# A change to a kernel

A Trainium2 kernel in raw Bass. Each change is traced through the code before it is run; then its result is given, and at the end why.

## The inputs

From the reference program:

~~~python
D_MODEL = 1024
BATCH = 1
SEQ = 256
DEPTH = 1
HEAD_DIM = 64
HEADS_PER_GROUP = 4
ATTN_GROUPS = ((128, 1), (512, 4), (2048, 16))
N_ATTN_HEADS = HEADS_PER_GROUP * len(ATTN_GROUPS)
ATTN_WIDTH = N_ATTN_HEADS * HEAD_DIM
KEYS_PER_QUERY = ATTN_GROUPS[0][0] // ATTN_GROUPS[0][1] + 1
MAX_WINDOW = max(w for w, _ in ATTN_GROUPS)
Q_BLOCK = 128
NEG_INF = -1e30
CONV_CH = 512
CONV_WIDTH = 31
N_BRANCHES = 2
IN_COLS = 2 * CONV_CH + 3 * ATTN_WIDTH + N_BRANCHES * D_MODEL
REL_BUCKETS = 32
REL_MAX_DISTANCE = 2048
PEER_HEADS = 8
PEER_N_KEYS = 128
PEER_N_EXPERTS = PEER_N_KEYS * PEER_N_KEYS
PEER_KEY_DIM = 256
PEER_TOPK = 16
TOKEN_CHUNK = 128
EPS = 1e-6
kernel_name = "hybrid_conv_dilattn_peer_block"
_drawn_inputs = setup_inputs
def setup_inputs(seed: int = 0) -> dict:
    key = jax.random.key(seed)
    ks = jax.random.split(key, 20)
    f32 = jnp.float32
    nrm = lambda k, shape, s: jax.random.normal(k, shape, f32) * s
    L, D = DEPTH, D_MODEL
    return {
        "x": nrm(ks[0], (BATCH, SEQ, D), 1.0),
        "w_in": nrm(ks[1], (L, D, IN_COLS), D ** -0.5),
        "conv_b_glu": nrm(ks[2], (L, 2 * CONV_CH), 0.02),
        "conv_dw_w": nrm(ks[3], (L, CONV_WIDTH, 1, CONV_CH), CONV_WIDTH ** -0.5),
        "conv_dw_b": nrm(ks[4], (L, CONV_CH), 0.02),
        "conv_ln_g": 1.0 + nrm(ks[5], (L, CONV_CH), 0.02),
        "conv_ln_b": nrm(ks[6], (L, CONV_CH), 0.02),
        "conv_w_proj": nrm(ks[7], (L, CONV_CH, D), CONV_CH ** -0.5),
        "conv_b_proj": nrm(ks[8], (L, D), 0.02),
        "q_norm_g": 1.0 + nrm(ks[9], (L, HEAD_DIM), 0.02),
        "k_norm_g": 1.0 + nrm(ks[10], (L, HEAD_DIM), 0.02),
        "rel_bias": nrm(ks[11], (REL_BUCKETS, N_ATTN_HEADS), 0.5),
        "attn_w_proj": nrm(ks[12], (L, ATTN_WIDTH, D), ATTN_WIDTH ** -0.5),
        "mix_w_out": nrm(ks[13], (L, D, D), D ** -0.5),
        "norm1_g": 1.0 + nrm(ks[14], (L, D), 0.02),
        "norm2_g": 1.0 + nrm(ks[15], (L, D), 0.02),
        "peer_w_q": nrm(ks[16], (L, D, PEER_HEADS * PEER_KEY_DIM), D ** -0.5),
        "peer_sub_keys": nrm(ks[17], (L, PEER_HEADS, 2, PEER_N_KEYS, PEER_KEY_DIM // 2), (PEER_KEY_DIM // 2) ** -0.5),
        "peer_u": nrm(ks[18], (L, PEER_N_EXPERTS, D), D ** -0.5),
        "peer_v": nrm(ks[19], (L, PEER_N_EXPERTS, D), 0.5),
    }
def setup_inputs(seed=0):
    import zlib
    import numpy as np
    out = dict(_drawn_inputs(seed))
    spreads = {}
    factors = {'q_norm_g': 5.217, 'k_norm_g': 6.511}
    for name, (base, spread) in spreads.items():
        noise = np.random.default_rng([zlib.crc32(name.encode()), seed]).standard_normal(out[name].shape)
        drawn = base * np.exp(spread * noise) if base else spread * noise
        out[name] = __import__('jax').numpy.asarray(drawn.astype(out[name].dtype))
    for name, factor in factors.items():
        out[name] = (out[name] * factor).astype(out[name].dtype)
    return out
~~~

## The kernel

This version passes the check below. Parts that the changes do not touch are left out, as marked.

~~~python
from contextlib import ExitStack
import numpy as np
import concourse.bass as bass
from concourse import mybir
F32 = mybir.dt.float32
F32R = mybir.dt.float32r
U32 = mybir.dt.uint32
F16 = mybir.dt.float16
ALU = mybir.AluOpType
ACT = mybir.ActivationFunctionType
AX = mybir.AxisListType
P = 128
D = 1024
T = 256
KB = D // P
TC = T // P
CONV_CH, TAPS = 512, 31
CB = CONV_CH // P
HEADS, HD = 12, 64
# ... lines 20 to 26 left out
EPS = 1e-6
NEG = -1e30
LOWEST = -3.0e38
BW = 384
T_GLU, T_QK, T_V, T_GATE = 0, 8, 20, 26
T_ATT, T_CONV, T_MIX, T_WQ = 42, 48, 52, 60
N_FRONT = 76
N_U = N_V = NK
RING = 4
LEAD = 3
CHUNK_STEPS = PH // 2 + 9
TOP_TILES = 48
EXP_TILE = 52
PICK_TILE = 60
HALF = NK // 2
GATE_SCALE = 2.0 ** 15
WARM_UP = 27
G_SHARED = N_FRONT + HALF + LEAD
TOK = 8
PAIR = 2
GROUPS_N = T // TOK
BIAS_AT = {6: (0, 1, 2)}
QSS_AT, KSS_AT, KB_AT = 16, 20, 22
SCORES_AT = {24: (0, 1), 25: (2, 3), 26: (4, 5), 27: (6, 7), 28: (8, 9), 30: (10, 11)}
WEIGHTS_AT = 32
# ... lines 52 to 64 stand in the diff
        if n < T_QK:
            order.append((("glu", n), n))
            if n == 2:
                order.append((("ssq1",), None))
        elif n < T_V:
            order.append((("qk", n - T_QK), n))
        elif n < T_GATE:
            order.append((("v", (n - T_V) // 2) if (n - T_V) % 2 else None, n))
        else:
            order.append((("gate", n - T_GATE), n))
        order += [(("bias", h), None) for h in BIAS_AT.get(n, ())]
        if n == QSS_AT:
            order.append((("qss",), None))
        if n == KSS_AT:
            order.append((("kss",), None))
        if KB_AT <= n < KB_AT + AB // 2:
            order.append((("kb", n - KB_AT), None))
# ... lines 82 to 87 stand in the diff
        for u in range(AB * b, AB * b + AB):
            if u % 8 == 7 and u != AB * b + AB - 1:
# ... lines 90 to 97 stand in the diff
    for u in range(HALVES):
        order.append((("wq", u), T_WQ + u))
        if u == 1:
            order.append((("ssq2",), None))
    return order
ORDER = jobs_in_order()
STEP_OF_JOB = {job: i + 1 for i, (job, _) in enumerate(ORDER) if job}
STEP_OF_TILE = {tile: i + 1 for i, (_, tile) in enumerate(ORDER) if tile is not None}
FRONT_STEPS = len(ORDER)
N_SC = 2 * HALVES // 4
JOBS = [job for job, _ in ORDER if job] + [("sc", j) for j in range(N_SC)]
_first_pT, _mix = JOBS.index(("pT", 0)), JOBS.index(("mix", 0))
BANK_OF = {job: i % 6 if i < _first_pT else (i - _mix + 6) % 8 if i < _mix else 4 + (i - _mix + 2) % 4
           for i, job in enumerate(JOBS)}
BY_DVE = ("glu", "kb", "score", "lnsum", "o", "conv", "attn", "mix", "wq")
def freed_by_dve(job):
    return job[0] in BY_DVE or (job[0] == "pT" and job[1] % 2 == 1)
FREED = {}
_n = {True: 0, False: 0}
for _job in JOBS:
    _n[freed_by_dve(_job)] += 1
    FREED[_job] = _n[freed_by_dve(_job)]
PAIRS = [(0, 2), (1, 3), (4, 6), (5, 7), (8, 10), (9, 11)]
C_N1, C_N2, C_GLU, C_DW, C_DWB = 0, 8, 16, 24, 24 + CB * TAPS
C_LNG = C_DWB + CB
C_LNB = C_LNG + CB
C_BP = C_LNB + CB
C_QG = C_BP + KB
C_KG = C_QG + 1
N_COLS = C_KG + 1
def hybrid_block(nc, x_t, front, cols, rel_bias, onehot, sub_keys, u_tiles, v_tiles, out):
    bias_row = nc.dram_tensor("bias_row", (HEADS, BW), F32, kind="Internal").ap()
    toeplitz = nc.dram_tensor("toeplitz", (HEADS, P * BW), F32, kind="Internal").ap()
    with ExitStack() as ctx:
# ... lines 132 to 135 left out
        bank = [ctx.enter_context(nc.psum_tensor(f"bank{i}", [P, 512], F32)) for i in range(8)]
# ... lines 137 to 146 left out
        ones = tmp("ones", [P, P])
        prm = tmp("prm", [P, N_COLS])
# ... lines 149 to 153 left out
        sq = tmp("sq", [P, KB, T])
        rs = tmp("rs", [P, 2, 512])
        u_pad = tmp("u_pad", [P, CB, TAPS - 1 + T])
        sig = tmp("sig", [P, CB, T])
        acc = tmp("acc", [P, CB, T])
# ... lines 159 to 161 left out
        bias = tmp("bias", [P, HEADS, T])
        prob = tmp("prob", [P, HEADS * BW])
        pT = tmp("pT", [P, 4, 3, P])
        rounded = tmp("rounded", [P, 2 * CB + 2 * AB, T], F32R)
        cu_hi, cu_lo = rounded[:, 0:CB, :], rounded[:, CB:2 * CB, :]
        o_hi, o_lo = rounded[:, 2 * CB:2 * CB + AB, :], rounded[:, 2 * CB + AB:, :]
# ... lines 168 to 184 left out
        rk = rs[0:HEADS, 1, 0:T]
# ... lines 186 to 188 left out
        S = part(112, 16).rearrange("p (u n) -> p u n", n=NK)
# ... lines 190 to 213 left out
        square_run, acc_pairs = sem("square_run"), sem("acc_pairs")
        hi_ready = sem("hi_ready")
        lo_ready = [sem(f"lo_ready{i}") for i in range(RING)]
        pe_step = sem("pe_step")
        act_evac, dve_evac = sem("act_evac"), sem("dve_evac")
# ... lines 219 to 228 left out
        centred, centred_sq, ln_out, silu, cu_h, cu_l, biased = [sem(s) for s in (
            "centred", "centred_sq", "ln_out", "silu", "cu_h", "cu_l", "biased")]
        gates_ready = sem("gates_ready")
        attn_gated, merged, m_hi = sem("attn_gated"), sem("merged"), sem("m_hi")
        chain = sem("chain")
# ... lines 234 to 245 left out
        def freed(eng, job):
            wait(eng, dve_evac if freed_by_dve(job) else act_evac, FREED[job])
        def job_done(eng, job):
            eng.wait_ge(pe_step, STEP_OF_JOB[job])
# ... lines 250 to 259 left out
        def split_hi(act_e, base, it, j):
            s = slot_of(base, j)
            wait_raw(act_e, base, it, j)
            if not (isinstance(it, int) and base + 4 * it + j < RING):
                wait(act_e, pe_step, step_of(base - 4, it, j))
            act_e.copy(hi[:, s, :], raw[:, s, :]).then_inc(hi_ready, 1)
# ... lines 266 to 278 left out
        def whole(k, round_):
            return sq[:, k, :] if round_ else bank[6][:, T:2 * T] if k % 2 else bank[7][:, 0:T]
        def copy_pT(eng, copy, h):
            job_done(eng, ("pT", h))
            if h >= 4:
                job_done(eng, ("o", (h - 4) // 2))
            copy(pT[:, h % 4, :, :], bank[BANK_OF[("pT", h)]][:, 0:3 * P].rearrange("p (a n) -> p a n", a=3))\
                .then_inc(dve_evac if freed_by_dve(("pT", h)) else act_evac, 1)
# ... lines 287 to 290 left out
        def _(sp):
# ... lines 292 to 297 left out
            for g in range(N_FRONT):
                load(front[g], g, 0, 0)
                if g == 2:
                    sp.dma_start(prm[:, KB:N_COLS], cols[:, KB:N_COLS]).then_inc(prm_in, 16)
# ... lines 302 to 304 left out
                if g == 11:
                    freed(sp, ("bias", GROUPS - 1))
# ... lines 307 to 311 left out
                if 13 <= g < 13 + HEADS // 2:
                    h = slice(2 * (g - 13), 2 * (g - 13) + 2)
                    sp.dma_start(toeplitz[h, :].rearrange("h (p w) -> p h w", w=BW),
                                 bias_row[h, :].unsqueeze(0).broadcast_to([P, 2, BW])).then_inc(bias_out, 16)
                if g == 20:
                    sp.wait_ge(bias_out, 16 * (HEADS // 2))
                if 20 <= g < 20 + HEADS // 2:
                    for h in (2 * (g - 20), 2 * (g - 20) + 1):
                        sp.dma_start(bias[:, h, :], toeplitz[h, P - 1:P - 1 + P * (BW - 1)].rearrange(
                            "(p w) -> p w", w=BW - 1)[:, 0:T]).then_inc(bias_in, 16)
                if g == T_MIX:
                    freed(sp, ("score", 11))
# ... lines 324 to 336 left out
        def _(pool):
            pool.memset(relx[BUCKETS:BUCKETS + 1, :], NEG).then_inc(const, 1)
            pool.wait_ge(const, 1)
            pool.memset(ones[:, :], 1.0).then_inc(const, 1)
            pool.memset(ident[:, :], 0.0).then_inc(const, 1)
            pool.memset(u_pad[:, :, 0:TAPS - 1], 0.0).then_inc(const, 1)
# ... lines 343 to 364 left out
                            split_lo(pool, base, it, j)
        @block.scalar
        def _(a):
            def split_norm(k, round_):
                a.wait_ge(normed, KB * round_ + k + 1)
                a.copy(nrm_hi[:, k, :], whole(k, round_)).then_inc(nhi, 1)
            def bias_rows(h):
                job_done(a, ("bias", h))
                a.copy(p3[0:HEADS, h, :], bank[BANK_OF[("bias", h)]][0:HEADS, 0:BW]).then_inc(act_evac, 1)
            a.dma_start(prm[:, C_N1:C_N1 + KB], cols[:, C_N1:C_N1 + KB]).then_inc(gain_in, 16)
            a.preload_act_table(ACT.Sqrt)
            a.wait_ge(gain_in, 16)
            for k in range(XG_ACT):
                if k % 4 == 0:
                    a.wait_ge(x_in[k // 4], 16)
                a.activation(xg_hi[:, k, :], resid[:, k, :], ACT.Copy, scale=prm[:, C_N1 + k:C_N1 + k + 1])\
                 .then_inc(xhi, 1)
            split_hi(a, 0, 0, 0)
            split_hi(a, 1, 0, 0)
            a.activation(sq[:, 0:4, :], resid[:, 0:4, :], ACT.Square).then_inc(squared, 1)
            split_hi(a, 2, 0, 0)
            for i in range(2):
                a.activation(bank[6 + i][:, :].rearrange("p (k t) -> p k t", t=T), resid[:, 4 + 2 * i:6 + 2 * i, :],
# ... lines 388 to 398 stand in the diff
                w = P * (c + 1)
                a.wait_ge(score_max, s + 1)
                for h in PAIRS[pair]:
                    pr = p3[:, h, c * P:c * P + w]
                    col = c * HEADS + h
                    a.activation(pr, pr, ACT.Exp, bias=negm[:, col:col + 1],
                                 accum_out=lsum[:, col:col + 1]).then_inc(exps, 1)
            def evac_front(n):
                if n < T_QK:
                    if n % 2 == 0:
                        b = n // 2
                        freed(a, ("glu", n))
                        a.activation(sig[:, b, :], sig[:, b, :], ACT.Sigmoid,
                                     bias=prm[:, C_GLU + CB + b:C_GLU + CB + b + 1]).then_inc(sig_ready, 1)
                elif n < T_V:
                    i = n - T_QK
                    job_done(a, ("qk", i))
                    b = bank[BANK_OF[("qk", i)]][:, 0:T]
                    if i == KB:
                        job_done(a, ("qss",))
                    elif i == 0:
                        a.wait_ge(nhi, KB)
                        a.wait_ge(nlo, KB)
                    a.activation(sq[:, i % KB, :], b, ACT.Square).then_inc(qk_sq, 1)
                    a.copy(qk[:, i, :], b).then_inc(act_evac, 1)
                elif n >= T_GATE:
                    i = n - T_GATE
                    job_done(a, ("gate", i))
                    a.copy(gsig[:, i, :], bank[BANK_OF[("gate", i)]][:, 0:T]).then_inc(act_evac, 1)
                if T_V <= n < T_GATE and (n - T_V) % 2:
                    i = (n - T_V) // 2
                    job_done(a, ("v", i))
                    a.copy(v[:, :, T * i:T * (i + 1)], bank[BANK_OF[("v", i)]][:, :].rearrange(
                        "p (c n) -> p c n", c=TC)).then_inc(act_evac, 1)
                for h in BIAS_AT.get(n, ()):
                    bias_rows(h)
                if n == QSS_AT:
                    job_done(a, ("qss",))
                    a.activation(rq[:, :], bank[BANK_OF[("qss",)]][:, 0:TC * HEADS], ACT.Sqrt, bias=HD * EPS)\
                     .then_inc(act_evac, 1)
                if n == KSS_AT:
                    job_done(a, ("kss",))
                    a.activation(rk, bank[BANK_OF[("kss",)]][0:HEADS, 0:T], ACT.Sqrt, bias=EPS, scale=1.0 / HD)\
                     .then_inc(act_evac, 1)
            def copy_o(b):
# ... lines 444 to 450 stand in the diff
                        split_norm(k, 0)
                if n == LNSUM_AT + 2:
                    job_done(a, ("kss",))
                    a.wait_ge(centred, 1)
                    a.activation(sq[:, 0:CB, :], u_pad[:, :, 0:T], ACT.Square).then_inc(centred_sq, 1)
                evac_front(n)
                for i in SCORES_AT.get(n - 2, ()):
                    exp_of(i)
                if n == WEIGHTS_AT:
                    a.wait_ge(exps, TC * HEADS)
                    a.activation(lnl[:, :], lsum[:, :], ACT.Ln).then_inc(lns, 1)
# ... lines 462 to 473 stand in the diff
                 .then_inc(gates_ready, 1)
            for n in range(T_ATT, T_CONV):
                if n == T_ATT:
                    gate_sigmoid(2)
                split_hi(a, n + LEAD, 0, 0)
# ... lines 479 to 498 stand in the diff
                if b % 2 == 0:
                    split_hi(a, T_CONV + b // 2 + LEAD, 0, 0)
                a.wait_ge(merged, b + 1)
                a.copy(nrm_hi[:, b, :], bank[BANK_OF[("conv", b)]][:, 0:T]).then_inc(m_hi, 1)
            for b in range(KB):
                split_hi(a, T_MIX + b + LEAD, 0, 0)
                freed(a, ("mix", b))
                a.activation(xg_hi[:, b, :], resid[:, b, :], ACT.Copy, scale=prm[:, C_N2 + b:C_N2 + b + 1])\
                 .then_inc(xhi, 1)
                a.activation(sq[:, b, :] if b else bank[0][:, 0:T], resid[:, b, :], ACT.Square).then_inc(squared, 1)
            for u in range(HALVES):
                split_hi(a, T_WQ + u + LEAD, 0, 0)
                if u == RS2_AT:
                    job_done(a, ("ssq2",))
                    a.activation(rs[:, 0, 0:T], bank[BANK_OF[("ssq2",)]][:, 0:T], ACT.Sqrt, bias=EPS, scale=1.0 / D)\
                     .then_inc(act_evac, 1)
                if 4 <= u < 4 + KB:
                    split_norm(u - 4, 1)
            for j in range(N_SC):
                a.wait_ge(sc_ready, j + 1)
                a.copy(S[:, 4 * j:4 * j + 4, :], bank[BANK_OF[("sc", j)]][:, :].rearrange(
                    "p (u n) -> p u n", n=NK)).then_inc(act_evac, 1)
# ... lines 521 to 523 left out
            a.preload_act_table(ACT.Gelu)
            with a.Fori(0, EXP_TILE // RING) as it:
                for j in range(RING):
                    split_hi(a, U0 + LEAD, it, j)
# ... lines 528 to 530 left out
            a.preload_act_table(ACT.Gelu)
            with a.Fori(EXP_TILE // RING, HALF // RING) as it:
                for j in range(RING):
                    split_hi(a, U0 + LEAD, it, j)
# ... lines 535 to 547 left out
            def key_round(it, first=False, last=False):
                for j in range(RING):
# ... lines 550 to 556 left out
                    split_hi(a, U0 + HALF + LEAD, it, j)
# ... lines 558 to 563 left out
            for half in range(2):
# ... lines 565 to 567 left out
                with a.Fori(0, HALF // RING - 1) as it:
                    for j in range(RING):
                        a_split(HALF * half + 1, it, j)
                        split_hi(a, V0 + HALF * half + LEAD, it, j)
                for j in range(RING):
                    if j < RING - 1:
                        a_split(HALF * (half + 1) - RING + 1, 0, j)
                    if half == 0 or j == 0:
                        split_hi(a, V0 + HALF * (half + 1) - RING + LEAD, 0, j)
# ... lines 577 to 581 left out
        def _(dve):
            links = [0]
            def link(ins):
                links[0] += 1
                ins.then_inc(chain, 1)
                dve.wait_ge(chain, links[0])
# ... lines 588 to 590 left out
            def normalise(gain, round_, ks):
# ... lines 592 to 595 left out
                inv = rs[:, 0, 0:T] if round_ else bank[6][:, 0:T]
                for k in ks:
# ... lines 598 to 600 left out
                    dve.scalar_tensor_tensor(out=whole(k, round_), in0=resid[:, k, :],
                                             scalar=prm[:, gain + k:gain + k + 1],
                                             in1=inv, op0=ALU.mult, op1=ALU.mult).then_inc(normed, 1)
# ... lines 604 to 606 left out
            def x_lo(k):
                dve.wait_ge(xhi, k + 1)
                i, gain = k % KB, (C_N1, C_N2)[k // KB] + k % KB
                dve.scalar_tensor_tensor(out=xg_lo[:, i, :], in0=resid[:, i, :], scalar=prm[:, gain:gain + 1],
                                         in1=xg_hi[:, i, :].bitcast(F32), op0=ALU.mult, op1=ALU.subtract)\
# ... lines 612 to 617 left out
            for k in range(XG_ACT, KB):
                dve.tensor_scalar(xg_hi[:, k, :], resid[:, k, :], prm[:, C_N1 + k:C_N1 + k + 1], None, ALU.mult)\
# ... lines 620 to 623 left out
            for i in range(2):
                part_ = bank[6 + i][:, :].rearrange("p (k t) -> p k t", t=T)
                dve.wait_ge(squared, 2 + i)
                dve.tensor_tensor(part_ if i else sq[:, 0:2, :], sq[:, 2 * i:2 * i + 2, :], part_, ALU.add)\
# ... lines 628 to 630 left out
            dve.tensor_tensor(sq[:, 0:2, :], sq[:, 0:2, :], part_, ALU.add).then_inc(pair_sums, 1)
            dve.wait_ge(prm_in, 16)
            dve.tensor_tensor(gains[:, :], prm[:, C_QG:C_QG + 1], prm[:, C_KG:C_KG + 1], ALU.mult).then_inc(gains_ready, 1)
            freed(dve, ("ssq1",))
            dve.reciprocal(rs[:, 0, 0:T], rs[:, 0, 0:T]).then_inc(rs_ready, 1)
            dve.wait_ge(rs_ready, 1)
            dve.tensor_copy(bank[6][:, 0:T], rs[:, 0, 0:T]).then_inc(rs_ready, 1)
            def times_rs(n, to):
                job_done(dve, ("glu", n))
                dve.tensor_tensor(to, bank[BANK_OF[("glu", n)]][:, 0:T], rs[:, 0, 0:T], ALU.mult).then_inc(dve_evac, 1)
            def glu(b):
                value = bank[BANK_OF[("glu", 2 * b + 1)]][:, 0:T]
                job_done(dve, ("glu", 2 * b + 1))
                dve.tensor_tensor(value, value, rs[:, 0, 0:T], ALU.mult).then_inc(value_scaled, 1)
                dve.wait_ge(value_scaled, b + 1)
                dve.wait_ge(sig_ready, b + 1)
                dve.scalar_tensor_tensor(out=u_pad[:, b, TAPS - 1:], in0=value, scalar=prm[:, C_GLU + b:C_GLU + b + 1],
                                         in1=sig[:, b, :], op0=ALU.add, op1=ALU.mult).then_inc(dve_evac, 1)
            def conv_tap(w):
                for b in range(CB):
                    src = u_pad[:, b, w:w + T]
                    wt = prm[:, C_DW + b * TAPS + w:C_DW + b * TAPS + w + 1]
                    part_sum = bank[6 + b // 2][:, (b % 2) * T:(b % 2 + 1) * T]
                    if w == 0:
                        dve.wait_ge(const, 4)
                        freed(dve, ("glu", 2 * b + 1))
                        dve.tensor_scalar(part_sum, src, wt, prm[:, C_DWB + b:C_DWB + b + 1], ALU.mult, ALU.add)\
                           .then_inc(tap, 1)
                    else:
                        dve.wait_ge(tap, CB * (w - 1) + b + 1)
                        dve.scalar_tensor_tensor(out=acc[:, b, :] if w == TAPS - 1 else part_sum, in0=src, scalar=wt,
                                                 in1=part_sum, op0=ALU.mult, op1=ALU.add).then_inc(tap, 1)
            def k_norm(i):
                two = qk[:, AB + 2 * i:AB + 2 * i + 2, :].rearrange("p a t -> p (a t)")
                job_done(dve, ("kb", i))
                if i == 0:
                    dve.wait_ge(gains_ready, 1)
                dve.scalar_tensor_tensor(out=two, in0=two, scalar=gains[:, 0:1], in1=bank[BANK_OF[("kb", i)]][:, :],
                                         op0=ALU.mult, op1=ALU.mult).then_inc(dve_evac, 1)
            def score(s):
# ... lines 671 to 673 left out
                job_done(dve, ("score", s))
                for r, h in enumerate(PAIRS[pair]):
                    col = c * HEADS + h
                    ins = dve.scalar_tensor_tensor(out=p3[:, h, c * P:c * P + w],
                                                   in0=bank[BANK_OF[("score", s)]][:, r * w:(r + 1) * w],
                                                   scalar=rq[:, col:col + 1], in1=bias[:, h, T - w:T],
                                                   op0=ALU.mult, op1=ALU.add)
                    ins.then_inc(dve_evac if r else biased, 1)
                freed(dve, ("score", s))
# ... lines 683 to 685 left out
            def group_weights():
                dve.wait_ge(lns, 1)
                link(dve.tensor_tensor(lse[:, :], lnl[:, :], negm[:, :], ALU.subtract))
                lse4 = lse[:, :].rearrange("p (c g s) -> p c s g", c=TC, g=GROUPS)
                for c in range(TC):
                    link(dve.tensor_reduce(gmax[:, c * SLOTS:(c + 1) * SLOTS], lse4[:, c], AX.X, ALU.max))
                for c in range(TC):
                    l3 = lse[:, c * HEADS:(c + 1) * HEADS].rearrange("p (g s) -> p g s", g=GROUPS)
                    m3 = gmax[:, c * SLOTS:(c + 1) * SLOTS].unsqueeze(1).broadcast_to([P, GROUPS, SLOTS])
                    dve.tensor_tensor(l3, l3, m3, ALU.subtract).then_inc(wexp, 1)
            def group_factors():
                dve.wait_ge(lns, 2)
                ew4 = ew[:, :].rearrange("p (c g s) -> p c s g", c=TC, g=GROUPS)
                for c in range(TC):
                    link(dve.tensor_reduce(gsum[:, c * SLOTS:(c + 1) * SLOTS], ew4[:, c], AX.X, ALU.add))
                for c in range(TC):
                    z3 = zz[:, c * HEADS:(c + 1) * HEADS].rearrange("p (g s) -> p g s", g=GROUPS)
                    l3 = lsum[:, c * HEADS:(c + 1) * HEADS].rearrange("p (g s) -> p g s", g=GROUPS)
                    g3 = gsum[:, c * SLOTS:(c + 1) * SLOTS].unsqueeze(1).broadcast_to([P, GROUPS, SLOTS])
                    link(dve.tensor_tensor(z3, l3, g3, ALU.mult))
                link(dve.reciprocal(fac[:, :], zz[:, :]))
                link(dve.tensor_tensor(fac[:, :], fac[:, :], ew[:, :], ALU.mult))
            def scale_probs(h):
                for c in range(TC):
                    pr = p3[:, h, c * P:(c + 1) * P + c * P]
                    col = c * HEADS + h
                    dve.tensor_scalar(pr, pr, fac[:, col:col + 1], None, ALU.mult).then_inc(scaled, 1)
            def low_o(b):
                dve.wait_ge(o_hi_ready, b + 1)
                dve.tensor_tensor(o_lo[:, b, :], bank[BANK_OF[("o", b)]][:, 0:T], o_hi[:, b, :].bitcast(F32),
# ... lines 716 to 722 left out
            for n in range(T_ATT):
# ... lines 724 to 727 left out
                if n < T_QK:
# ... lines 729 to 732 left out
                for w_ in TAPS_AT.get(n, ()):
                    conv_tap(w_)
                if n == T_QK - 1:
                    dve.wait_ge(const, 8)
                    dve.tensor_copy(ksel[:, :, :].rearrange("p b (r d) -> p b r d", r=2),
                                    ident[0:HEADS, 0:HEADS].rearrange("p (b r) -> p b r", r=2).unsqueeze(3)
                                    .broadcast_to([HEADS, AB, 2, HD])).then_inc(rk_ready, 1)
                if n == QSS_AT + 1:
                    freed(dve, ("qss",))
                    dve.reciprocal(rq[:, :], rq[:, :]).then_inc(rq_ready, 1)
                if n == KSS_AT + 1:
                    freed(dve, ("kss",))
                    dve.reciprocal(rk, rk).then_inc(rk_ready, 1)
                if KB_AT < n <= KB_AT + AB // 2:
                    k_norm(n - KB_AT - 1)
                if n == min(SCORES_AT) + 1:
                    dve.wait_ge(bias_in, 16 * HEADS)
                    dve.wait_ge(rq_ready, 1)
                for i in SCORES_AT.get(n - 1, ()):
                    score(i)
                if n == WEIGHTS_AT + 1:
                    group_weights()
                if n == WEIGHTS_AT + 2:
# ... lines 756 to 785 stand in the diff
                dve.wait_ge(gates_ready, b // 4 + 1)
                job_done(dve, ("attn", b))
                dve.tensor_tensor(gsig[:, KB + b, :], bank[BANK_OF[("attn", b)]][:, 0:T], gsig[:, KB + b, :],
                                  ALU.mult).then_inc(dve_evac, 1)
            def low_merged(b):
                dve.wait_ge(m_hi, b + 1)
                dve.tensor_tensor(nrm_lo[:, b, :], bank[BANK_OF[("conv", b)]][:, 0:T], nrm_hi[:, b, :].bitcast(F32),
                                  ALU.subtract).then_inc(dve_evac, 1)
            freed(dve, ("attn", KB - 1))
            for b in range(KB):
                if b % 2 == 0:
                    lo_of(T_CONV + b // 2 + LEAD)
                value = bank[BANK_OF[("conv", b)]][:, 0:T]
                job_done(dve, ("conv", b))
                dve.wait_ge(gates_ready, 2 + b // 4 + 1)
                dve.scalar_tensor_tensor(out=value, in0=value, scalar=prm[:, C_BP + b:C_BP + b + 1], in1=gsig[:, b, :],
                                         op0=ALU.add, op1=ALU.mult).then_inc(attn_gated, 1)
                dve.wait_ge(attn_gated, b + 1)
                dve.tensor_tensor(value, value, gsig[:, KB + b, :], ALU.add).then_inc(merged, 1)
                if b:
                    low_merged(b - 1)
            low_merged(KB - 1)
            for b in range(KB):
                lo_of(T_MIX + b + LEAD)
                if b > 1:
                    dve.wait_ge(squared, 3 + b)
                    wait(dve, square_run, b - 2)
                    dve.tensor_tensor(bank[0][:, 0:T] if b < KB - 1 else sq[:, 0, :], bank[0][:, 0:T], sq[:, b - 1, :],
                                      ALU.add).then_inc(square_run, 1)
                job_done(dve, ("mix", b))
                dve.tensor_tensor(resid[:, b, :], bank[BANK_OF[("mix", b)]][:, 0:T], resid[:, b, :], ALU.add)\
# ... lines 817 to 820 left out
            def times_rs2(u):
                job_done(dve, ("wq", u))
                dve.tensor_tensor(qT[:, u, :], bank[BANK_OF[("wq", u)]][:, 0:T], rs[:, 0, 0:T], ALU.mult)\
                   .then_inc(dve_evac, 1)
            for u in range(HALVES):
                lo_of(T_WQ + u + LEAD)
                if u == RS2_AT:
                    freed(dve, ("ssq2",))
                    link(dve.reciprocal(rs[:, 0, 0:T], rs[:, 0, 0:T]))
# ... lines 830 to 853 left out
            def candidates(c):
                t3 = topv[:, c * HALVES:(c + 1) * HALVES, :]
                link(dve.tensor_tensor(cand[:, :, :].rearrange("p h (a b) -> p h a b", a=TOPK),
                                       t3[:, 0::2, :].unsqueeze(3).broadcast_to([P, PH, TOPK, TOPK]),
                                       t3[:, 1::2, :].unsqueeze(2).broadcast_to([P, PH, TOPK, TOPK]), ALU.add))
            def lookup(c, w, stage):
# ... lines 860 to 862 left out
                if stage == 0:
                    link(dve.tensor_tensor(e3, pos.unsqueeze(2).broadcast_to([P, PH * TOPK, TOPK]),
                                           iota[:, 0:TOPK].unsqueeze(1).broadcast_to([P, PH * TOPK, TOPK]),
                                           ALU.is_equal))
                elif stage == 1:
                    tf = topf[:, c * HALVES + w:(c + 1) * HALVES:2, :].unsqueeze(2).broadcast_to([P, PH, TOPK, TOPK])
                    link(dve.tensor_tensor(e4, e4, tf, ALU.mult))
                else:
                    link(dve.tensor_reduce(sel[:, w, c, :], e3, AX.X, ALU.add))
            def top_step(i):
                if i < HALVES:
                    if i % 2 == 0:
                        freed(dve, ("sc", i // 2))
                    top16([(topv[:, u, :], topi[:, u, :], S[:, u, :]) for u in (2 * i, 2 * i + 1)])
                elif i == HALVES:
                    link(dve.tensor_copy(topf[:, :, :], topi[:, :, :]))
                else:
# ... lines 880 to 887 left out
                    elif r == PH // 2 + 1:
                        link(dve.tensor_scalar(bc1[:, both], besti[:, both], 4, None, ALU.logical_shift_right))
                        link(dve.tensor_scalar(bc2[:, both], besti[:, both], 15, None, ALU.bitwise_and))
                        link(dve.tensor_copy(cf1[:, both], bc1[:, both]))
                        link(dve.tensor_copy(cf2[:, both], bc2[:, both]))
                    elif r < PH // 2 + 8:
                        lookup(c, *divmod(r - PH // 2 - 2, 3))
                    else:
                        b3 = bestv[:, c * PH:(c + 1) * PH, :]
                        x3 = ex[:, both].rearrange("p (u k) -> p u k", k=TOPK)
                        ins = dve.tensor_tensor(x3, b3, b3[:, :, 0:1].broadcast_to([P, PH, TOPK]), ALU.subtract)
                        if c:
                            ins.then_inc(top_done, 1)
                        else:
                            link(ins)
            def softmax_gates():
                dve.wait_ge(gexp, 1)
                e3 = ex[:, :].rearrange("p (u k) -> p u k", k=TOPK)
                link(dve.tensor_reduce(zs[:, 0, :], e3, AX.X, ALU.add))
                link(dve.reciprocal(zs[:, 1, :], zs[:, 0, :]))
                dve.tensor_tensor(gate[:, :, :].rearrange("p c (u k) -> p (c u) k", k=TOPK), e3,
                                  zs[:, 1, :].unsqueeze(2).broadcast_to([P, TC * PH, TOPK]), ALU.mult)\
                   .then_inc(gate_ready, 1)
            weights = [21] * HALVES + [10] + TC * ([23] + [35] * (PH // 2) + [8] + [23] * 6 + [3])
            tile_of = [int(TOP_TILES * sum(weights[:n]) / sum(weights)) for n in range(len(weights))]
# ... lines 913 to 921 left out
            link(dve.tensor_scalar(pickf[:, 0, :], bank[7][:, 0:T], GATE_SCALE, None, ALU.mult))
            picked = pickf[:, 0, :].rearrange("p (a b) -> p a b", b=PAIR)
            link(dve.tensor_copy(parts[:, :, 0, :], picked))
# ... lines 925 to 927 left out
            def one_hots(half, it, g):
# ... lines 929 to 932 left out
                def at(x, m):
                    return x.rearrange("p (a b) -> p a b", b=PAIR).unsqueeze(2).broadcast_to([P, TOK // PAIR, m, PAIR])
                def every_pair(x, m):
                    return x.unsqueeze(1).broadcast_to([P, TOK // PAIR, m, PAIR])
# ... lines 937 to 942 left out
                dve.tensor_tensor(
                    ohB[:, g % 2].rearrange("p a i n b -> p (a i) n b"),
                    eqB[:, :, :, :].unsqueeze(2).broadcast_to([P, TOK // PAIR, 2, HALF, PAIR]),
                    parts[:, two, :, :].rearrange("p a i b -> p (a i) b").unsqueeze(2)
                    .broadcast_to([P, 2 * TOK // PAIR, HALF, PAIR]), ALU.mult).then_inc(spread, 1)
            def multiply(half, it, g):
# ... lines 949 to 952 left out
                dve.scalar_tensor_tensor(out=av, in0=gv, scalar=1.0 / GATE_SCALE, in1=av, op0=ALU.mult, op1=ALU.mult)\
# ... lines 954 to 959 left out
            def add_halves(it, j):
                dve.wait_ge(crossed, it * 4 + (j + 1))
                dve.tensor_tensor(half_sum[:, j % 2, :], bank[4 + j % 2][:, 0:T], half_sum[:, j % 2, :], ALU.add)\
# ... lines 963 to 1005 left out
        def _(pe):
            done = [0]
            def step(ins):
                done[0] += 1
                ins.then_inc(pe_step, 1)
            def start(job):
                before = [other for other in JOBS[:JOBS.index(job)] if BANK_OF[other] == BANK_OF[job]]
                if before:
                    freed(pe, before[-1])
                return bank[BANK_OF[job]]
# ... lines 1016 to 1026 left out
            def bias_row(h):
                b = start(("bias", h))
                step(pe.matmul(b[0:HEADS, 0:BW], relx[:, :], oneh[:, h, :], start=True, stop=True))
            pe.wait_ge(const, 2)
            for _ in range(WARM_UP):
                pe.matmul(bank[5][:, 0:P], ones[:, :], ones[:, :], start=True, stop=True)
# ... lines 1033 to 1040 left out
            def low_products(b, n):
# ... lines 1042 to 1045 left out
                step(ins)
            def first_tiles():
# ... lines 1048 to 1056 left out
                for k in range(2):
                    ins = pe.matmul(b[:, 0:T], ones[:, :], sq[:, k, :], start=k == 0, stop=k == 1)
                step(ins)
            def two_tiles(jobs, tiles, parts_ready, vec_hi, vec_lo):
                banks = [start(job) for job in jobs]
                for k in range(KB):
                    parts_ready(k)
                    for b, n in zip(banks, tiles):
                        ins = product(b[:, 0:T], n % RING, [(k, k)], vec_hi, vec_lo, n, 0, 0,
                                      first=k == 0, last=k == KB - 1)
                        if k == KB - 1:
                            step(ins)
            def q_sums(c):
                b = start(("qss",)) if c == 0 else bank[BANK_OF[("qss",)]]
                if c == 0:
                    pe.wait_ge(qk_sq, AB)
                for i in range(AB):
                    col = c * HEADS + 2 * i
                    ins = pe.matmul(b[:, col:col + 2], sq[:, i, c * P:(c + 1) * P], kmask[:, HEADS - 2:HEADS],
                                    start=c == 0 and i == 0, stop=True, skip_group_check=True)
                if c == TC - 1:
                    step(ins)
            def k_sums():
                b = start(("kss",))
                pe.wait_ge(qk_sq, 2 * AB)
                for i in range(AB):
                    ins = pe.matmul(b[0:HEADS, 0:T], kmask[:, HEADS - 2 - 2 * i:2 * HEADS - 2 - 2 * i],
                                    sq[:, (AB + i) % KB, :], start=i == 0, stop=i == AB - 1)
                step(ins)
            def spread_k(i):
# ... lines 1087 to 1091 left out
                step(ins)
            def v_tile_of(n):
                i, r = divmod(n - T_V, 2)
                b = start(("v", i)) if r == 0 else bank[BANK_OF[("v", i)]]
# ... lines 1096 to 1104 left out
                step(ins)
            def scores(two):
# ... lines 1107 to 1109 left out
                freed(pe, ("kb", two[0] % len(PAIRS) // 2))
                for r in range(2):
                    for b, s in zip(banks, two):
# ... lines 1113 to 1116 left out
                        if r:
                            step(ins)
            def turn(h):
# ... lines 1120 to 1124 left out
                step(ins)
            def attend(bl):
                b = start(("o", bl))
                for r in range(2):
                    freed(pe, ("pT", 2 * bl + r))
# ... lines 1130 to 1135 left out
                step(ins)
            for n in range(T_ATT):
# ... lines 1138 to 1141 left out
                elif n < T_QK:
                    step(full(n, ("glu", n), xg_hi, xg_lo))
                elif n < T_V:
                    if n == T_QK:
                        pe.wait_ge(nlo, KB)
                    step(full(n, ("qk", n - T_QK)))
                elif n < T_GATE:
                    v_tile_of(n)
                else:
                    step(full(n, ("gate", n - T_GATE)))
                if n in BIAS_AT:
                    pe.wait_ge(rel_in, 32)
                    for h in BIAS_AT[n]:
                        bias_row(h)
                if n in (QSS_AT - 1, QSS_AT):
                    q_sums(n - QSS_AT + 1)
                if n == KSS_AT:
                    k_sums()
                if KB_AT <= n < KB_AT + AB // 2:
                    spread_k(n - KB_AT)
                if n in SCORES_AT:
                    scores(SCORES_AT[n])
                if n == LNSUM_AT:
                    b = start(("lnsum",))
                    pe.wait_ge(acc_pairs, 1)
# ... lines 1167 to 1172 stand in the diff
                for h in TURN_AT.get(n, ()):
                    turn(h)
                for bl in ATTEND_AT.get(n, ()):
                    attend(bl)
            for b_ in range(KB):
                b = start(("attn", b_))
                units = list(range(AB * b_, AB * b_ + AB))
                for u in units:
                    n = T_ATT + u // 8
                    if b_ == 0:
                        freed(pe, ("o", u))
                    ins = product(b[:, 0:T], n % RING, [(u % 8, u % AB)], o_hi, o_lo, n, 0, 0,
# ... lines 1185 to 1196 stand in the diff
                b = start(("conv", b_))
                step(product(b[:, 0:T], n % RING, [((b_ % 2) * CB + k, k) for k in range(CB)], cu_hi, cu_lo, n, 0, 0))
            two_tiles([("mix", 0), ("mix", 1)], [T_MIX, T_MIX + 1], lambda k: freed(pe, ("conv", k)), nrm_hi, nrm_lo)
            for b_ in range(2, KB):
                step(full(T_MIX + b_, ("mix", b_)))
            two_tiles([("wq", 0), ("wq", 1)], [T_WQ, T_WQ + 1], lambda k: pe.wait_ge(xlo, KB + k + 1), xg_hi, xg_lo)
            b = start(("ssq2",))
            pe.wait_ge(square_run, KB - 2)
            pe.wait_ge(squared, 3 + KB)
            pe.matmul(b[:, 0:T], ones[:, :], sq[:, 0, :], start=True, stop=False)
            step(pe.matmul(b[:, 0:T], ones[:, :], sq[:, KB - 1, :], start=False, stop=True))
            for u in range(2, HALVES):
                step(full(T_WQ + u, ("wq", u), xg_hi, xg_lo))
                if u == 2:
                    freed(pe, ("mix", KB - 1))
                    for c in range(TC):
                        for k in range(KB):
                            ins = pe.matmul(bank[2 * c + k // 4][:, (k % 4) * P:(k % 4 + 1) * P],
                                            resid[:, k, c * P:(c + 1) * P], ident[:, :],
                                            start=k % 4 == 0, stop=False, skip_group_check=True)
                    ins.then_inc(y_began, 1)
            assert done[0] == FRONT_STEPS
            pe.wait_ge(sk_in, 16)
            for j in range(N_SC):
                b = start(("sc", j))
                for r in range(4):
                    c, u = divmod(4 * j + r, HALVES)
                    freed(pe, ("wq", u))
# ... lines 1225 to 1227 left out
            for job in JOBS[-4:]:
                if BANK_OF[job] < 6:
                    freed(pe, job)
# ... lines 1231 to 1264 left out
            freed(pe, ("sc", N_SC - 1))
# ... lines 1266 to 1325 left out
def kernel(**inputs):
    from concourse.bacc import Bacc
    from concourse.bass_utils import run_bass_kernel_spmd
    a = {k: np.asarray(x) for k, x in inputs.items()}
# ... lines 1330 to 1333 left out
    glu = [b for pair in zip(range(CB, 2 * CB), range(CB)) for b in pair]
    n_in = a["w_in"].shape[2] // P
    n_v = 2 * CB + 2 * AB
    w_v = a["w_in"][0][:, n_v * P:(n_v + AB) * P].reshape(KB, P, AB // 2, 2, P).transpose(2, 0, 3, 1, 4)\
        .reshape(-1, 8, P, P).transpose(0, 2, 1, 3).reshape(-1, P, 8 * P)
    front = np.concatenate([
        tiles(a["w_in"][0], glu + list(range(2 * CB, n_v))),
# ... lines 1341 to 1349 left out
    cols = np.concatenate([
        col(a["norm1_g"][0]), col(a["norm2_g"][0]), col(a["conv_b_glu"][0]),
        a["conv_dw_w"][0, :, 0].reshape(TAPS, CB, P).transpose(2, 1, 0).reshape(P, CB * TAPS),
# ... lines 1353 to 1365 left out
    arrays = {k: np.ascontiguousarray(x) for k, x in arrays.items()}
    nc = Bacc("TRN2", target_bir_lowering=False, num_devices=1)
    args = [nc.dram_tensor(k, x.shape, mybir.dt.from_np(x.dtype), kind="ExternalInput").ap()
            for k, x in arrays.items()]
# ... lines 1370 to 1373 left out
~~~

## The check

Each version is built for the chip and then run in the instruction-level simulator with its race detector on. The run must end, and the outputs must be finite and agree with the reference within bounds. A version can fail by a data race, a semaphore race, a deadlock, NaN or inf, wrong values, a read of memory that it has not written, or a refusal by the build. The simulator fills memory that was never written with NaN and refuses most reads of bytes that still belong to an earlier tile.

## Change 1, to the kernel above

~~~diff
--- before.py
+++ after.py
@@ -52,13 +52,16 @@
 SCALE_AT = {35: (0, 1, 2, 3), 36: (4, 5, 6, 7), 37: (8, 9), 38: (10, 11)}
 TURN_AT = {36: (0, 1), 37: (2, 3), 38: (4, 5), 39: (6, 7), 40: (8, 9, 10, 11)}
 ATTEND_AT = {37: (0,), 38: (1,), 39: (2,), 40: (3,), 41: (4, 5)}
-LNSUM_AT = 38
+LNSUM_AT, LNVAR_AT = 33, 37
 RS2_AT = 2
 XG_ACT = 5
 NORM_AT = {2: (0, 1), 3: (2, 3), 4: (4, 5), 5: (6, 7)}
+TAPS_IN = {8: 1, 9: 2, 10: 2, 11: 2, 12: 1, 13: 2, 14: 2, 15: 2, 16: 1, 17: 2, 18: 2, 19: 2, 20: 1, 21: 1, 22: 2,
+           23: 1, 24: 1, 25: 1, 26: 1, 27: 1, 30: 1}
 TAPS_AT = {}
-for _w in range(TAPS):
-    TAPS_AT.setdefault(T_QK + (_w * 4 // 5 if _w < 18 else 14 + _w - 17), []).append(_w)
+for _n, _count in TAPS_IN.items():
+    _first = sum(c for n, c in TAPS_IN.items() if n < _n)
+    TAPS_AT[_n] = range(_first, _first + _count)
 def jobs_in_order():
     order = []
     for n in range(T_ATT):
@@ -82,6 +85,8 @@
         order += [(("score", i), None) for i in SCORES_AT.get(n, ())]
         if n == LNSUM_AT:
             order.append((("lnsum",), None))
+        if n == LNVAR_AT:
+            order.append((("lnvar",), None))
         order += [(("pT", h), None) for h in TURN_AT.get(n, ())]
         order += [(("o", bl), None) for bl in ATTEND_AT.get(n, ())]
     for b in range(KB):
@@ -90,8 +95,6 @@
                 order.append((None, T_ATT + u // 8))
         last = AB * b + AB - 1
         order.append((("attn", b), T_ATT + last // 8 if last % 8 == 7 else None))
-        if b == 1:
-            order.append((("lnvar",), None))
     for n in range(CB):
         order += [(("conv", 2 * n), None), (("conv", 2 * n + 1), T_CONV + n)]
     order += [(("mix", b), T_MIX + b) for b in range(KB)]
@@ -388,11 +391,12 @@
                              ACT.Square).then_inc(squared, 1)
             split_hi(a, 3, 0, 0)
             split_hi(a, 4, 0, 0)
-            split_hi(a, 5, 0, 0)
             job_done(a, ("ssq1",))
             a.activation(rs[:, 0, 0:T], bank[BANK_OF[("ssq1",)]][:, 0:T], ACT.Sqrt, bias=EPS, scale=1.0 / D)\
              .then_inc(act_evac, 1)
             a.preload_act_table(ACT.Sigmoid)
+            split_hi(a, 5, 0, 0)
+            split_hi(a, 6, 0, 0)
             a.wait_ge(prm_in, 16)
             def exp_of(s):
                 c, pair = divmod(s, len(PAIRS))
@@ -444,7 +448,7 @@
                 job_done(a, ("o", b))
                 a.copy(o_hi[:, b, :], bank[BANK_OF[("o", b)]][:, 0:T]).then_inc(o_hi_ready, 1)
             for n in range(T_ATT):
-                if n > 2:
+                if n > 3:
                     split_hi(a, n + LEAD, 0, 0)
                 if n in NORM_AT:
                     for k in NORM_AT[n]:
@@ -462,12 +466,23 @@
                 if n == WEIGHTS_AT + 1:
                     a.wait_ge(wexp, TC)
                     a.activation(ew[:, :], lse[:, :], ACT.Exp).then_inc(lns, 1)
-                    a.preload_act_table(ACT.Sigmoid)
+                    a.preload_act_table(ACT.Sqrt)
                 for h in TURN_AT.get(n, ()):
                     if not freed_by_dve(("pT", h)):
                         copy_pT(a, a.copy, h)
                 for b in ATTEND_AT.get(n, ()):
                     copy_o(b)
+                if n == LNVAR_AT:
+                    job_done(a, ("lnvar",))
+                    a.activation(rs[:, 0, 0:T], bank[BANK_OF[("lnvar",)]][:, 0:T], ACT.Sqrt, bias=EPS,
+                                 scale=1.0 / CONV_CH).then_inc(act_evac, 1)
+                    a.preload_act_table(ACT.Silu)
+                if n in (LNVAR_AT + 2, LNVAR_AT + 3):
+                    a.wait_ge(ln_out, 1)
+                    for i in range(2 * (n - LNVAR_AT - 2), 2 * (n - LNVAR_AT - 1)):
+                        a.activation(acc[:, i, :], acc[:, i, :], ACT.Silu, bias=prm[:, C_LNB + i:C_LNB + i + 1],
+                                     scale=prm[:, C_LNG + i:C_LNG + i + 1]).then_inc(silu, 1)
+            a.preload_act_table(ACT.Sigmoid)
             def gate_sigmoid(i):
                 freed(a, ("gate", 2 * KB - 1))
                 a.activation(gsig[:, 4 * i:4 * i + 4, :], gsig[:, 4 * i:4 * i + 4, :], ACT.Sigmoid)\
@@ -479,20 +494,11 @@
                 if n == T_ATT + 1:
                     gate_sigmoid(3)
                 if n == T_ATT + 2:
-                    gate_sigmoid(0)
-                    gate_sigmoid(1)
-                    job_done(a, ("lnvar",))
-                    a.activation(rs[:, 0, 0:T], bank[BANK_OF[("lnvar",)]][:, 0:T], ACT.Sqrt, bias=EPS,
-                                 scale=1.0 / CONV_CH).then_inc(act_evac, 1)
-                    a.preload_act_table(ACT.Silu)
-                if n == T_ATT + 3:
-                    a.wait_ge(ln_out, 1)
-                    for i in range(CB):
-                        a.activation(acc[:, i, :], acc[:, i, :], ACT.Silu, bias=prm[:, C_LNB + i:C_LNB + i + 1],
-                                     scale=prm[:, C_LNG + i:C_LNG + i + 1]).then_inc(silu, 1)
-                if n == T_ATT + 4:
                     a.wait_ge(silu, CB)
                     a.copy(cu_hi[:, :, :], acc[:, :, :]).then_inc(cu_h, 1)
+                if n in (T_ATT + 3, T_ATT + 4):
+                    gate_sigmoid(n - T_ATT - 3)
+                if n == T_ATT + 4:
                     a.preload_act_table(ACT.Sqrt)
             job_done(a, ("gate", 2 * KB - 1))
             for b in range(KB):
@@ -756,30 +762,31 @@
                     group_factors()
                 for h in SCALE_AT.get(n, ()):
                     scale_probs(h)
-                if n == LNSUM_AT - 2:
+                if n == LNSUM_AT - 1:
                     dve.wait_ge(tap, CB * TAPS)
                     dve.tensor_tensor(sq[:, CB:CB + 2, :], acc[:, 0:2, :], acc[:, 2:4, :], ALU.add).then_inc(acc_pairs, 1)
                 if n == LNSUM_AT + 1:
                     job_done(dve, ("lnsum",))
                     dve.tensor_scalar(rs[:, 1, 0:T], bank[BANK_OF[("lnsum",)]][:, 0:T], 1.0 / CONV_CH, None, ALU.mult)\
                        .then_inc(dve_evac, 1)
+                if n == LNVAR_AT - 1:
+                    dve.wait_ge(centred_sq, 1)
+                    dve.tensor_tensor(sq[:, CB:CB + 2, :], sq[:, 0:2, :], sq[:, 2:4, :], ALU.add).then_inc(acc_pairs, 1)
                 attention_after(n - 1)
+                if n == LNVAR_AT + 1:
+                    freed(dve, ("lnvar",))
+                    link(dve.reciprocal(rs[:, 0, 0:T], rs[:, 0, 0:T]))
+                    dve.tensor_tensor(acc[:, :, :], u_pad[:, :, 0:T], rs[:, 0:1, 0:T].broadcast_to([P, CB, T]), ALU.mult)\
+                       .then_inc(ln_out, 1)
                 if n == LNSUM_AT + 1:
                     freed(dve, ("lnsum",))
                     dve.tensor_tensor(u_pad[:, :, 0:T], acc[:, :, :], rs[:, 1:2, 0:T].broadcast_to([P, CB, T]),
                                       ALU.subtract).then_inc(centred, 1)
             attention_after(T_ATT - 1)
-            dve.wait_ge(centred_sq, 1)
-            dve.tensor_tensor(sq[:, CB:CB + 2, :], sq[:, 0:2, :], sq[:, 2:4, :], ALU.add).then_inc(acc_pairs, 1)
             for b in range(KB):
                 if T_ATT + b < T_CONV:
                     lo_of(T_ATT + b + LEAD)
-                if b == 3:
-                    freed(dve, ("lnvar",))
-                    link(dve.reciprocal(rs[:, 0, 0:T], rs[:, 0, 0:T]))
-                    dve.tensor_tensor(acc[:, :, :], u_pad[:, :, 0:T], rs[:, 0:1, 0:T].broadcast_to([P, CB, T]), ALU.mult)\
-                       .then_inc(ln_out, 1)
-                if b == KB - 2:
+                if b == KB // 2:
                     dve.wait_ge(cu_h, 1)
                     dve.tensor_tensor(cu_lo[:, :, :], acc[:, :, :], cu_hi[:, :, :].bitcast(F32), ALU.subtract)\
                        .then_inc(cu_l, 1)
@@ -1167,6 +1174,12 @@
                     for k in range(2):
                         ins = pe.matmul(b[:, 0:T], ones[:, :], sq[:, CB + k, :], start=k == 0, stop=k == 1)
                     step(ins)
+                if n == LNVAR_AT:
+                    b = start(("lnvar",))
+                    pe.wait_ge(acc_pairs, 2)
+                    for k in range(2):
+                        ins = pe.matmul(b[:, 0:T], ones[:, :], sq[:, CB + k, :], start=k == 0, stop=k == 1)
+                    step(ins)
                 if n == min(TURN_AT):
                     pe.wait_ge(tap, CB * TAPS)
                     freed(pe, ("v", AB // 2 - 1))
@@ -1185,12 +1198,6 @@
                                   first=u == units[0], last=u == units[-1])
                     if u == units[-1] or u % 8 == 7:
                         step(ins)
-                if b_ == 1:
-                    b = start(("lnvar",))
-                    pe.wait_ge(acc_pairs, 2)
-                    for k in range(2):
-                        ins = pe.matmul(b[:, 0:T], ones[:, :], sq[:, CB + k, :], start=k == 0, stop=k == 1)
-                    step(ins)
             pe.wait_ge(cu_l, 1)
             for b_ in range(KB):
                 n = T_CONV + b_ // 2
~~~

### Trace

1. The diff, in order.
 - Constants: `LNSUM_AT` 38→33, new `LNVAR_AT` 37; `TAPS_AT` is built from `TAPS_IN`.
 - `jobs_in_order`: lnvar moves from after attn 1 to n=37, which changes `BANK_OF`, `FREED` and `STEP_OF_JOB`.
 - ACT: `split_hi` of tile 5 moves behind ssq1's Sqrt, tile 6 goes before the loop, and the loop guard becomes `n > 3`.
 - ACT: the lnvar Sqrt (`rs[:, 0]`) and Silu (`acc`) move into the front loop; `cu_hi` and `gate_sigmoid(0/1)` are shifted.
 - DVE: both `acc_pairs` sums, `ln_out` and `cu_lo` move.
 - PE: the lnvar matmuls move to n=37.

2. Taps. The `TAPS_IN` counts sum 7 (n=8..11), 14 (to 15), 21 (to 19), 25 (to 22), 30 (to 27), 31 (at 30). All of 0..30 occur once, ascending. Tap 0 stays at n=8. Tap 30 writes `acc` at n=30; the sum at n=32 waits `tap` ≥ 124 first. Closed.

3. Job numbering: glu0=0, ssq1=3, bias 8..10, glu7=11, qk0=12, qss=21, kss=25, v0=26, kb0=27, score0=31, gate0=36, score11=48, gate7=51, lnsum=52, gate8=53, gate9=54, gate10=55, pT0=56, pT1=57, gate11=58, lnvar=59, pT2=60, pT3=61, o0=62, gate12=63, pT4=64, o1=66, gate13=67, attn0=80, conv0=88, mix0=96. Below 56 the bank is i%6; from 56 to 95 it is (i-90)%8. lnsum gets bank 4, pT0 bank 6, pT1 bank 7, gate11 bank 0, lnvar bank 1, pT2 bank 2, pT3 bank 3, o0 bank 4. Banks 6 and 7 hold the tap sums until tap 30, and `pe.wait_ge(tap, CB * TAPS)` at n=36 precedes pT0. lnvar's predecessor in bank 1 is gate10, freed by ACT at n=36. PE issues gate11, lnvar, then the turns, matching `STEP_OF_JOB`.

4. `FREED` assumes each engine evacuates in JOBS order. DVE: score 10/11 at n=31, lnsum at n=34, then pT1, which is the list order. ACT at n=37: the list has gate11, lnvar, pT2. The code runs `evac_front(37)`, then `copy_pT(a, a.copy, 2)`, `copy_o(0)`, and only then the lnvar Sqrt with `act_evac`. With gate11 at count N-1, lnvar's `FREED` is N, yet pT2's copy makes N and the Sqrt makes N+1. A wait for lnvar can thus pass before the Sqrt.

5. Who is exposed on PE? Bank 1 is next used by gate13 (67) at n=39, whose `start` waits N. Before it, `attend(1)` at n=38 does `freed(pe, ("pT", 2))`, which is N+1, the Sqrt itself. pT2's own bank 2 goes next to pT6 (68) with a wait of N+1. PE is ordered.

6. Who is exposed on DVE? At n=38 `freed(dve, ("lnvar",))` waits N, then the reciprocal reads and overwrites `rs[:, 0]`. `low_o(0)` waits only for `copy_o(0)`, which is issued before the Sqrt. Another edge may exist: ACT's n=38 trip starts with `split_hi(a, 41)`, incrementing `hi_ready` after the Sqrt in the same queue, and the Trainium skill's PSUM page calls ScalarE's queue strict FIFO. The visible DVE loops pair lows and highs at equal index (`lo_of(T_ATT + b + LEAD)` against `split_hi(a, n + LEAD)`). If the DVE front loop begins with `lo_of(n + LEAD)`, its wait for tile 41's high part lies behind the Sqrt. Those lines (724 to 727) are left out. PE needs tile 41's low part at n=41, and such a call fits the count there. The miscount is real; whether it bites rests on that unseen line.

7. Does the layer-norm chain form a cycle? DVE 32 writes `sq[:, 4:6]`; PE 33 does lnsum; DVE 34 scales it and writes `centred`; ACT 35 squares into `sq[:, 0:4]`; DVE 36 sums; PE 37 does lnvar; ACT 37 Sqrt; DVE 38 `ln_out`; ACT 39 and 40 Silu. Each wait points to an earlier or equal n. ACT 37's `copy_o(0)` needs PE `attend(0)`, which needs pT1 from DVE 37, before DVE's lnvar wait. PE 38's pT3 wait is met by the DVE copy in `attention_after(37)`, placed before that wait. No cycle.

8. Overwrites. `sq` held the key squares, read by `k_sums` at n=20; DVE passed `freed(dve, ("kss",))` at n=21 and ACT has `job_done(a, ("kss",))`. The second write of `sq[:, 4:6]` follows `job_done(dve, ("lnsum",))`. `rs[:, 1]` overlays `rk`, read by `spread_k` up to n=24; `k_norm` waited on those jobs before n=34. `rs[:, 0]` was last read in the glu steps, long before. The centred write of `u_pad[:, :, 0:T]` follows all taps, already waited on.

9. ACT tables and gates. Sqrt is loaded after the weight Exp, Silu after the lnvar Sqrt, Sigmoid after the loop, Sqrt again at T_ATT+4. Silu runs i=0,1 at n=39 and 2,3 at n=40, giving `silu`=4. `cu_hi` at n=44 waits it. Sigmoids run 2, 3, 0, 1 at n=42, 43, 45, 46, so `gates_ready` thresholds still name the same quarters. `cu_lo` at DVE b=4 waits `cu_h` from ACT n=44, earlier than tile 49's split at n=46. Closed.

10. Tile 5's split now follows `job_done(a, ("ssq1",))`. PE's ssq1 needs DVE's `pair_sums`. A DVE `lo_of(5)` issued before `pair_sums` would close a cycle; lines 612 to 630 hide parts of that stretch. Tile 5's split already needed PE's tile 1 to finish, so its low part naturally belongs late. Tiles 3 and 4 are still split before ssq1, and tile 6 waits only on tile 2, which precedes ssq1 on PE. No cycle appears in the printed lines.

11. Weighing. The riskiest new access is DVE's reciprocal of `rs[:, 0]` at n=38, whose nominal wait is one count too low. The likely closing edge is the tile-41 high/low handshake at the head of that trip. A race there would be the first fault if that edge is absent; a deadlock around tile 5 is the lesser risk. Everything else closes, so the forecast is a pass with moderate confidence.

Verdict before the run: it passes the check (chance of passing: 68 in 100).

### Result

The version failed with a data race.

~~~text
RaceCondition: Single-core race (core 0)
READ(rs) without proper synchronization with prior op WRITE(rs) which is Activation instruction #138, but this READ is only synchronized with Activation instructions through #137.
Prior Instruction I-790 : ACT Activation wait:S[pe_step]>=63 out=[dt.float32@rs_set:[[1024, 128], [1, 256]]] in=[dt.float32@bank1_set:[[512, 128], [1, 256]], 0.000001, 0.001953125, 0] func=ActivationFunctionType.Sqrt  update:S[act_evac]++1
Current Instruction I-2076 : DVE Reciprocal wait:S[act_evac]>=35 out=[dt.float32@rs_set:[[1024, 128], [1, 256]]] in=[dt.float32@rs_set:[[1024, 128], [1, 256]]]  update:S[chain]++1
~~~

## Trying a fix

Step 4 found this fault. The unsynchronised read is DVE's reciprocal of `rs`, waiting `act_evac` >= 35, lnvar's `FREED`; in code pT2's copy makes 35 and the Sqrt (`pe_step` >= 63) makes 36. Step 6's hoped-for edge did not cover Activation #138. The Sqrt must precede pT2's copy, as in `JOBS`.

~~~diff
--- before.py
+++ after.py
@@ -468,4 +468,9 @@
                     a.activation(ew[:, :], lse[:, :], ACT.Exp).then_inc(lns, 1)
                     a.preload_act_table(ACT.Sqrt)
+                if n == LNVAR_AT:
+                    job_done(a, ("lnvar",))
+                    a.activation(rs[:, 0, 0:T], bank[BANK_OF[("lnvar",)]][:, 0:T], ACT.Sqrt, bias=EPS,
+                                 scale=1.0 / CONV_CH).then_inc(act_evac, 1)
+                    a.preload_act_table(ACT.Silu)
                 for h in TURN_AT.get(n, ()):
                     if not freed_by_dve(("pT", h)):
@@ -473,9 +478,4 @@
                 for b in ATTEND_AT.get(n, ()):
                     copy_o(b)
-                if n == LNVAR_AT:
-                    job_done(a, ("lnvar",))
-                    a.activation(rs[:, 0, 0:T], bank[BANK_OF[("lnvar",)]][:, 0:T], ACT.Sqrt, bias=EPS,
-                                 scale=1.0 / CONV_CH).then_inc(act_evac, 1)
-                    a.preload_act_table(ACT.Silu)
                 if n in (LNVAR_AT + 2, LNVAR_AT + 3):
                     a.wait_ge(ln_out, 1)
~~~

ACT now evacuates gate11, lnvar, pT2, so the Sqrt makes count 35 and pT2's copy 36, and the waits of DVE, `gate13` and pT2's readers name the right instruction. No cycle is added: PE issues lnvar before pT2, and its inputs come from ACT 35 and DVE 36. Totals are unchanged. The remaining risk is a second fault hidden behind this one, perhaps around the moved splits or layer-norm buffers. Chance of passing: 88 in 100.

The patched version passed the check.

The run confirms the reordering: with the Sqrt ahead of pT2's copy no race is reported, and no second fault shows. It was not run on a chip. The patch cures the fault, keeping lnvar at n=37. pT2's copy and `copy_o(0)` now stand behind the Sqrt. Its `job_done` holds them back from nothing they could do sooner, since PE issues lnvar's matmuls before pT2's turn and both copies wait for later values of `pe_step`. The Silu table load now also precedes them, which the count does not need. The printed lines show no other place to mend.

## Why change 1 failed

The rule comes from the code: `freed` waits for `FREED[job]`, a position among the jobs that one engine frees. Where ACT raises `act_evac` in another order than `JOBS`, the wait for a job that comes late can pass before its instruction. Before the change lnvar stood behind every gate and pT job, and ACT ran its Sqrt at `T_ATT + 2`, after all of them, so list and code agreed.

A chip would be exposed too (not run): the Trainium skill's architecture page says engines run in parallel and synchronize only through semaphores. The reciprocal could read stale `rs`, or the late Sqrt could overwrite its result, giving wrong layer-norm scales.

The trace in hindsight. Step 4 derived the miscount correctly. Step 6 then gave it away. It supposed that DVE waits at n=38 for tile 41's high part ("If the DVE front loop begins with `lo_of(n + LEAD)`"), and step 11 promoted this to "The likely closing edge".

No printed line supplies that edge. The visible DVE loops it extrapolated from start at `T_ATT`. A strict FIFO on ACT orders nothing for DVE without a wait on an instruction at or behind the Sqrt. On the printed lines step 11 should have forecast a data race.

Step 5's finding for PE holds. Step 10's worry about tile 5 is not borne out, since the patched version keeps that order and passes.

To carry over. When a job moves in a list that yields semaphore counts, compare each evacuating engine's issue order with the list inside every loop trip. Where a job's instruction comes later than its place in the list, its user is safe only if some other wait, direct or through a chain, reaches that instruction; count on such a wait only where the printed lines show it.
